# A change to a kernel

A Trainium2 kernel in Tile for eight cores. Each change is traced through the code before it is run; then its result is given, and at the end why.

## The inputs

From the reference program:

~~~python
D_MODEL = 1024
BATCH = 1
SEQ = 512
DEPTH = 1
N_HEADS = 8
N_KV = 2
GQ = N_HEADS // N_KV
HD = 64
Q_WIDTH = N_HEADS * HD
KV_WIDTH = N_KV * HD
WINDOW = 128
BLK = 128
N_FGROUPS = 4
FG_DIM = 128
F_WIDTH = N_FGROUPS * FG_DIM
N_BUCKETS = 32
MAX_DIST = 128
D_FF = 2816
EPS = 1e-6
NEG = -1e30
IN_WIDTH = Q_WIDTH + 2 * KV_WIDTH + F_WIDTH + 2 * D_MODEL
kernel_name = "hybrid_window_gqa_fnet_gated_macaron"
_drawn_inputs = setup_float32
def setup_float32(seed: int = 0) -> dict:
    key = jax.random.key(0)
    ks = jax.random.split(key, 20)
    f32 = jnp.float32
    def w(k, shape, fan_in):
        return jax.random.normal(k, shape, f32) * (fan_in ** -0.5)
    def gain(k, shape):
        return 1.0 + 0.02 * jax.random.normal(k, shape, f32)
    return {
        "x": jax.random.normal(ks[0], (BATCH, SEQ, D_MODEL), f32),
        "g_ffn1": gain(ks[1], (DEPTH, D_MODEL)),
        "w_up1": w(ks[2], (DEPTH, D_MODEL, 2 * D_FF), D_MODEL),
        "w_down1": w(ks[3], (DEPTH, D_FF, D_MODEL), D_FF),
        "g_mix": gain(ks[4], (DEPTH, D_MODEL)),
        "w_in": w(ks[5], (DEPTH, D_MODEL, IN_WIDTH), D_MODEL),
        "b_gate": 0.01 * jax.random.normal(ks[6], (DEPTH, 2 * D_MODEL), f32),
        "sink": 0.5 * jax.random.normal(ks[7], (DEPTH, N_HEADS), f32),
        "rel_bias": 0.5 * jax.random.normal(ks[8], (N_BUCKETS, N_HEADS), f32),
        "w_branch_a": w(ks[9], (DEPTH, Q_WIDTH, D_MODEL), Q_WIDTH),
        "w_branch_b": w(ks[10], (DEPTH, F_WIDTH, D_MODEL), F_WIDTH),
        "w_out": w(ks[11], (DEPTH, D_MODEL, D_MODEL), D_MODEL),
        "g_ffn2": gain(ks[12], (DEPTH, D_MODEL)),
        "w_up2": w(ks[13], (DEPTH, D_MODEL, 2 * D_FF), D_MODEL),
        "w_down2": w(ks[14], (DEPTH, D_FF, D_MODEL), D_FF),
        "g_final": gain(ks[15], (D_MODEL,)),
    }
def setup_float32(seed=0):
    import zlib
    import numpy as np
    out = dict(_drawn_inputs(seed))
    spreads = {}
    factors = {'g_ffn1': 6.11,
     'g_mix': 7.208,
     'b_gate': 64.0,
     'sink': 8.0,
     'g_ffn2': 7.717,
     'g_final': 8.168}
    for name, (base, spread) in spreads.items():
        noise = np.random.default_rng([zlib.crc32(name.encode()), seed]).standard_normal(out[name].shape)
        drawn = base * np.exp(spread * noise) if base else spread * noise
        out[name] = __import__('jax').numpy.asarray(drawn.astype(out[name].dtype))
    for name, factor in factors.items():
        out[name] = (out[name] * factor).astype(out[name].dtype)
    return out
def setup_inputs():
    return {k: jnp.asarray(v).astype(jnp.bfloat16) for k, v in setup_float32(0).items()}
~~~

## The kernel

This version passes the check below.

~~~python
import numpy as np
import ml_dtypes
import concourse.bass as bass
import concourse.tile as tile
from concourse import mybir
BF = mybir.dt.bfloat16
F32 = mybir.dt.float32
F16 = mybir.dt.float16
I32 = mybir.dt.int32
MAGIC = float(0x5F204000)
RS_R1, RS_B, RS_C0, RS_C3 = 2.0172807434242364, -1.3375883791519332, 1.765450589203098, -0.6877953664671215
ACT = mybir.ActivationFunctionType
ALU = mybir.AluOpType
AX = mybir.AxisListType
ENG = mybir.EngineType
ALL = ("core_a", "core_b", "hbm")
EPS = 1e-6
HID = 352
UPW = 2 * HID
ACTN = {(0, 1), (-1, 0), (-1, 1), (-1, 2), (-1, 3), (0, 2), (0, 3), (1, 0), (1, 1), (1, 2), (1, 3), (2, 1), (2, 2)}
def input_shard_spec():
    return {
        "w_down1": (None, ALL, None),
        "w_down2": (None, ALL, None),
        "w_branch_a": (None, None, ALL),
        "w_branch_b": (None, None, ALL),
        "w_out": (None, ALL, None),
    }
def _constants():
    p = np.arange(128)
    ident = np.eye(128)
    ones = np.full((128, 128), 1.0 / 1024)
    sel = (p[:, None] % 16 == np.arange(16)[None, :]).astype(np.float64)
    ang = 2 * np.pi * np.outer(p, p) / 128
    one = np.ones((128, 64))
    epsr = np.zeros((128, 128))
    epsr[0] = np.float32(EPS).astype(ml_dtypes.bfloat16).astype(np.float64)
    epsr[1] = EPS - epsr[0]
    cst = np.concatenate([ident, ones, 0.5 * sel, epsr, one, np.cos(ang), np.sin(ang), ident[::-1]], axis=1)
    s = np.arange(512)
    k1 = np.arange(257)
    k2 = np.arange(1, 256)
    a1 = 2 * np.pi * (np.outer(s, k1) % 512) / 512
    a2 = 2 * np.pi * (np.outer(s, k2) % 512) / 512
    dft = np.concatenate([np.cos(a1), np.sin(a2)], axis=1) / 256.0
    dft = dft.reshape(4, 128, 512).transpose(1, 0, 2).reshape(128, 2048)
    rel = np.arange(512) - 255
    n = np.abs(rel)
    half, max_exact = 16, 8
    n_safe = np.maximum(n, 1).astype(np.float32)
    large = max_exact + (np.log(n_safe / max_exact) / np.log(128 / max_exact) * (half - max_exact)).astype(np.int32)
    large = np.minimum(large, half - 1)
    bucket = (rel > 0).astype(np.int32) * half + np.where(n < max_exact, n, large)
    onehot = np.zeros((33, 512))
    for i in range(512):
        if n[i] <= 128:
            onehot[bucket[i], i] = 1.0
        else:
            onehot[32, i] = -1e30
    bf = lambda a: np.ascontiguousarray(a.astype(np.float32)).astype(ml_dtypes.bfloat16)
    return bf(cst), bf(dft), bf(onehot)
def kernel(tc, ins, outs):
    nc = tc.nc
    out = outs[0]
    cst_np, dft_np, oh_np = _constants()
    cst_d = nc.inline_tensor(cst_np, name="cst_tab")
    dft_d = nc.inline_tensor(dft_np, name="dft_tab")
    oh_d = nc.inline_tensor(oh_np, name="oh_tab")
    sync, act, dve, pe, pool = nc.sync, nc.scalar, nc.vector, nc.tensor, nc.gpsimd
    pid = sync.partition_id()
    from contextlib import ExitStack
    with ExitStack() as es:
        sb = es.enter_context(tc.sbuf_pool(name="sb", bufs=1))
        wk = es.enter_context(tc.sbuf_pool(name="wk", bufs=2))
        dr = es.enter_context(tc.tile_pool(name="dr", bufs=1, space=bass.MemoryType.DRAM))
        psA = es.enter_context(tc.psum_pool(name="psA", bufs=4))
        psD = es.enter_context(tc.psum_pool(name="psD", bufs=2))
        psS = es.enter_context(tc.psum_pool(name="psS", bufs=2))
        def mm_tile():
            return psA.tile([128, 512], F32, name="mm")
        def dn_tile():
            return psD.tile([128, 512], F32, name="dn")
        def sm_tile():
            return psS.tile([128, 512], F32, name="sm")
        xloc = sb.tile([64, 1024], BF, name="xloc")
        cst = sb.tile([128, 464], BF, name="cst")
        trg = sb.tile([128, 384], BF, name="trg")
        ident, ones = cst[:, 0:128], cst[:, 128:256]
        sel50, epsr, one = cst[:, 256:272], cst[0:2, 272:400], cst[0:2, 400:464]
        cosd, sind = trg[:, 0:128], trg[:, 128:256]
        g1b = sb.tile([8, 128], BF, name="g1b")
        gb = sb.tile([24, 128], BF, name="gb")
        gbg = sb.tile([2, 128], BF, name="gbg")
        wu = [sb.tile([128, 8 * UPW + 32], BF, name=f"wu{l}") for l in range(2)]
        wd = [sb.tile([128, 3, 1024], BF, name=f"wd{l}") for l in range(2)]
        wqk = sb.tile([128, 8, 128], BF, name="wqk")
        wvf = sb.tile([128, 8, 128], BF, name="wvf")
        wg = sb.tile([128, 2, 8, 128], BF, name="wg")
        wba = sb.tile([64, 8, 128], BF, name="wba")
        wbb = sb.tile([128, 4, 128], BF, name="wbb")
        wo = sb.tile([128, 1024], BF, name="wo")
        dft = sb.tile([128, 4, 512], BF, name="dft")
        oh = sb.tile([33, 512], BF, name="oh")
        rb = sb.tile([33, 1], BF, name="rb")
        skb = sb.tile([1, 1], BF, name="skb")
        scr = dr.tile([1, 512], BF, name="scr")
        bias = sb.tile([128, 384], BF, name="bias")
        brev = sb.tile([128, 384], BF, name="brev")
        w_in = ins["w_in"][0]
        def UPIECE(l, k, i, gated=False):
            v = wu[l][:, 0 : 8 * UPW].rearrange("p (c k f) -> p c k f", c=8, k=2)
            src = ins["w_up1" if l == 0 else "w_up2"][0].rearrange("(c p) (k f) -> p c k f", p=128, k=2)
            sl = slice(4 * i, 4 * i + 4)
            if gated:
                gate(v[0:1, 4 * i, k, 0:1])
            sync.dma_start(out=v[:, sl, k], in_=src[:, sl, k, bass.ds(pid * HID, HID)])
        def load_down(l, w):
            sync.dma_start(out=wd[l][:, 0:2, :], in_=w[0, 0:256].rearrange("(c p) f -> p c f", p=128))
            sync.dma_start(out=wd[l][0:96, 2, :], in_=w[0, 256:352])
        def load_in(dst, start, n):
            sync.dma_start(out=dst, in_=w_in[:, bass.ds(start, n)].rearrange("(c p) f -> p c f", p=128))
        def gate(t):
            dve.memset(t, 0.0)
        act.dma_start(out=cst[:], in_=cst_d[:, 0:464])
        act.dma_start(out=g1b[:], in_=ins["g_ffn1"][0].rearrange("(c p) -> c p", p=128))
        xr = ins["x"][0].rearrange("(j r) d -> j r d", j=4)
        sync.dma_start(out=xloc[:], in_=xr[:, bass.ds(pid * 16, 16), :])
        UPIECE(0, 0, 0)
        UPIECE(0, 0, 1)
        UPIECE(0, 1, 0)
        def SMALL():
            for i, g in enumerate(("g_mix", "g_ffn2", "g_final")):
                src = ins[g][0] if len(ins[g].shape) == 2 else ins[g][:]
                sync.dma_start(out=gb[8 * i : 8 * i + 8, :], in_=src.rearrange("(c p) -> c p", p=128))
            bg = ins["b_gate"][0].rearrange("(k r p) -> k r p", k=2, p=128)
            sync.dma_start(out=gbg[:], in_=bg[:, bass.ds(pid, 1), :].rearrange("k r p -> (k r) p"))
            sync.dma_start(out=rb[0:32, :], in_=ins["rel_bias"][:, bass.ds(pid, 1)])
            sync.dma_start(out=skb[:], in_=ins["sink"][:, bass.ds(pid, 1)])
            sync.dma_start(out=oh[:], in_=oh_d[:, :])
        def LOADS1():
            gate(wd[0][0:1, 0, 0:1])
            load_down(0, ins["w_down1"])
            sync.dma_start(out=trg[:], in_=cst_d[:, 464:848])
            sync.dma_start(out=wbb[:], in_=ins["w_branch_b"][0].rearrange("(c p) f -> p c f", p=128))
            SMALL()
            load_in(wqk[:, :, 0:64], pid * 64, 64)
            load_in(wqk[:, :, 64:128], (pid // 4) * 64 + 512, 64)
            load_in(wvf[:, :, 0:64], (pid // 4) * 64 + 640, 64)
            load_in(wvf[:, :, 64:128], pid * 64 + 768, 64)
            for h in range(2):
                sync.dma_start(out=dft[:, 2 * h : 2 * h + 2].rearrange("p c k -> p (c k)"), in_=dft_d[:, 1024 * h : 1024 * h + 1024])
        def GPIECE(k, h):
            gate(wg[0:1, k, 4 * h, 0:1])
            start = pid * 128 + (1280 + 1024 * k)
            src = w_in[:, bass.ds(start, 128)].rearrange("(c p) f -> p c f", p=128)
            sync.dma_start(out=wg[:, k, 4 * h : 4 * h + 4], in_=src[:, 4 * h : 4 * h + 4])
        def APIECE():
            gate(wba[0:1, 0, 0:1])
            sync.dma_start(out=wba[:], in_=ins["w_branch_a"][0].rearrange("(c p) f -> p c f", p=64))
        def OPIECE():
            gate(wo[0:1, 0:1])
            sync.dma_start(out=wo[:], in_=ins["w_out"][0])
        def WPIECE(h):
            w = ins["w_down2"]
            gate(wd[1][0:1, h, 0:1])
            n = 96 if h == 2 else 128
            sync.dma_start(out=wd[1][0:n, h, :], in_=w[0, h * 128 : h * 128 + n])
        hsrc = [[sb.tile([128, 128], F16, name=f"hs{s}{j}") for j in range(4)] for s in range(3)]
        hall = [[sb.tile([128, 8, 8, 16], F16, name=f"ha{s}{j}") for j in range(4)] for s in range(3)]
        rc = [[sb.tile([128, 1024], BF, name=f"rc{s}{j}") for j in range(4)] for s in range(3)]
        rt = sb.tile([128, 512], BF, name="rt")
        rtall = sb.tile([128, 8, 512], BF, name="rtall")
        ot = [sb.tile([64, 128], BF, name=f"ot{n}") for n in range(4)]
        otall = [sb.tile([64, 8, 128], BF, name=f"oa{n}") for n in range(4)]
        yall = [sb.tile([128, 1024], BF, name=f"yall{j}") for j in range(4)]
        shared = [t[:] for s in range(3) for t in hall[s] + rc[s]] + [rtall[:]] + [t[:] for t in otall] + [t[:] for t in yall]
        cc = es.enter_context(tc.collective(replica_groups=[list(range(8))], shared_outs=shared, sems=40))
        semi = iter(cc.sems)
        def gather(dst, src, pat, dst_ap=None):
            s = next(semi)
            dst_ap = dst[:] if dst_ap is None else dst_ap
            n = cc.remote_dma_broadcast_einops(dst_ap, src, remote_sem=s, repeat=pat)
            cc.wait_inc(s, n, acquire=[dst_ap])
        def gatherh(dst, src):
            gather(dst, src[:], "R p f -> S p R f", dst_ap=dst[:].rearrange("p r c q -> p r (c q)"))
        def scatter(dst, src):
            s = next(semi)
            n = cc.remote_dma_broadcast_einops(dst[:], src[:], remote_sem=s, rearrange="R (S q) f -> S (R q) f")
            cc.wait_inc(s, n, acquire=[dst[:]])
        es.enter_context(tc.manual_schedule(engines={ENG.PE, ENG.Activation, ENG.DVE, ENG.Pool, ENG.SP}))
        gT = sb.tile([128, 34], F32, name="gT")
        xT = sb.tile([128, 8, 64], F32, name="xT")
        dve.memset(wu[0][:, 8 * UPW :], 0.0)
        dve.memset(wu[1][:, 8 * UPW :], 0.0)
        dve.memset(rb[32:33, :], 1.0)
        warm = sb.tile([128, 512], BF, name="warm")
        dve.memset(warm[:], 0.0)
        zr = sb.tile([128, 32], BF, name="zr")
        zx = sb.tile([64, 32], BF, name="zx")
        ssel = sb.tile([128, 4, 32], F32, name="ssel")
        gfin = sb.tile([128, 256], BF, name="gfin")
        yTs = [sb.tile([128, 8, 32], BF, name=f"yT{j}") for j in range(3)]
        for zt in [zr[:], zx[32:64, :], ssel[:], gfin[:]] + [t[:] for t in yTs]:
            dve.memset(zt, 0.0)
        dum = sb.tile([1, 2], F32, name="dum")
        dve.memset(dum[:], 1.0)
        def rsq(m, n, nm):
            r = wk.tile([128, n], F32, name=nm)
            act.activation(r[:], m, ACT.Abs_reciprocal_sqrt, scale=RS_C3 * RS_C3)
            return r
        def RSQLOAD():
            act.activation(dum[:, 1:2], dum[:, 0:1], ACT.Abs_reciprocal_sqrt)
        def SILULOAD():
            act.activation(dum[:, 1:2], dum[:, 0:1], ACT.Silu)
        def EXPLOAD():
            act.activation(dum[:, 1:2], dum[:, 0:1], ACT.Exp)
        def rsqrt(m, n, nm):
            y = wk.tile([128, n], F32, name=nm + "y")
            t = wk.tile([128, n], F32, name=nm + "t")
            q = wk.tile([128, n], F32, name=nm + "q")
            dve.tensor_scalar(y[:].bitcast(I32), m.bitcast(I32), -0.5, MAGIC, op0=ALU.mult, op1=ALU.add)
            dve.tensor_tensor(t[:], y[:], y[:], op=ALU.mult)
            dve.tensor_tensor(t[:], t[:], m, op=ALU.mult)
            dve.scalar_tensor_tensor(q[:], t[:], RS_B, t[:], op0=ALU.add, op1=ALU.mult)
            dve.scalar_tensor_tensor(y[:], t[:], RS_R1, y[:], op0=ALU.subtract, op1=ALU.mult)
            dve.scalar_tensor_tensor(y[:], q[:], RS_C0, y[:], op0=ALU.add, op1=ALU.mult)
            return y
        def warmup(n, w=512):
            junk = sm_tile()
            for _ in range(n):
                pe.matmul(junk[:, 0:w], lhsT=warm[:, 0:128], rhs=warm[:, 0:w], start=True, stop=True)
        RSQLOAD()
        warmup(6)
        t = sm_tile()
        pe.matmul(t[:, 0:8], lhsT=g1b[:], rhs=ident[0:8, 0:8], start=True, stop=True)
        act.activation(gT[:, 0:8], t[:, 0:8], ACT.Copy, scale=RS_C3)
        x0 = sm_tile()
        for c in range(8):
            pe.matmul(x0[:, c * 16 : c * 16 + 16], lhsT=xloc[0:16, c * 128 : c * 128 + 128], rhs=ident[0:16, 0:16], start=True, stop=True)
        x0v = x0[:, 0:128].rearrange("p (c t) -> p c t", c=8)
        sq00 = sb.tile([128, 8, 16], BF, name="sq00")
        act.activation(sq00[:], x0v, ACT.Square)
        xp = mm_tile()
        for c in range(8):
            pe.matmul(xp[:, c * 64 : c * 64 + 64], lhsT=xloc[:, c * 128 : c * 128 + 128], rhs=ident[0:64, 0:64], start=True, stop=True)
        xpv = xp[:].rearrange("p (c t) -> p c t", c=8)
        ss0 = sm_tile()
        pe.matmul(ss0[:, 0:16], lhsT=epsr, rhs=one[:, 0:16], start=True, stop=False)
        for c in range(8):
            pe.matmul(ss0[:, 0:16], lhsT=ones, rhs=sq00[:, c, :], start=False, stop=(c == 7))
        rs0 = rsq(ss0[:, 0:16], 16, "rn")
        sq0 = sb.tile([128, 8, 64], BF, name="sq0")
        act.activation(sq0[:], xpv, ACT.Square)
        g8 = gT[:, 0:8].unsqueeze(2)
        gx00 = sb.tile([128, 8, 16], F32, name="gx00")
        dve.tensor_tensor(gx00[:], x0v, g8.to_broadcast([128, 8, 16]), op=ALU.mult)
        def hmul(dst, gx, rsb, s, j):
            if (s, j) in ACTN:
                dve.scalar_tensor_tensor(dst, gx, -1.0, rsb, op0=ALU.mult, op1=ALU.mult)
            else:
                dve.tensor_tensor(dst, gx, rsb, op=ALU.mult)
        def hput(j, gx, rs):
            hmul(hsrc[0][j][:].rearrange("p (c q) -> p c q", c=8), gx, rs.unsqueeze(1).to_broadcast([128, 8, 16]), -1, j)
            gatherh(hall[0][j], hsrc[0][j])
        hput(0, gx00[:], rs0[:])
        UPIECE(0, 1, 1, gated=True)
        ssp = sm_tile()
        pe.matmul(ssp[:, 0:64], lhsT=epsr, rhs=one, start=True, stop=False)
        for c in range(8):
            pe.matmul(ssp[:, 0:64], lhsT=ones, rhs=sq0[:, c, :], start=False, stop=(c == 7))
        rsr = rsq(ssp[:, 0:64], 64, "r0")
        act.activation(xT[:], xpv, ACT.Copy)
        SILULOAD()
        gx0 = sb.tile([128, 8, 64], F32, name="gx0")
        dve.tensor_tensor(gx0[:], xpv, g8.to_broadcast([128, 8, 64]), op=ALU.mult)
        warmup(4)
        for j in range(1, 4):
            hput(j, gx0[:, :, 16 * j : 16 * j + 16], rsr[:, 16 * j : 16 * j + 16])
        LOADS1()
        xres = [[xT[:, :, 16 * j : 16 * j + 16] for j in range(4)]]
        for s in range(3):
            xres.append([sb.tile([128, 8, 16], F32, name=f"xr{s}{j}")[:] for j in range(4)])
        hid = {}
        gu = {}
        def upmm(l, j, base):
            ha = hall[0 if l == 0 else 2][j]
            t = mm_tile()
            for h in range(3):
                for c in range(8):
                    o = c * UPW + base + h * 128
                    pe.matmul(t[:, h * 128 : h * 128 + 128], lhsT=wu[l][:, o : o + 128], rhs=ha[:, :, c, :], start=(c == 0), stop=(c == 7))
            return t
        def UPA(l, j):
            g = upmm(l, j, 0)
            a = wk.tile([128, 384], F32, name="ag")
            act.activation(a[:], g[:, 0:384], ACT.Silu)
            gu[l, j] = a
        def UPB(l, j):
            a = gu[l, j]
            u = upmm(l, j, HID)
            hd = wk.tile([128, 3, 128], BF, name="hd")
            dve.tensor_tensor(hd[:].rearrange("p h t -> p (h t)"), a[:], u[:, 0:384], op=ALU.mult)
            hid[l, j] = hd
        def evac_rs(s, j, tiles):
            pd = wk.tile([128, 1024], BF, name="pd")
            if s == 1 and j == 9:
                act.activation(pd[:, 0:512], tiles[0][:], ACT.Copy)
            else:
                dve.tensor_copy(pd[:, 0:512], tiles[0][:])
            act.activation(pd[:, 512:1024], tiles[1][:], ACT.Copy)
            scatter(rc[s][j], pd)
        def DOWN(l, j):
            hd = hid[l, j]
            tiles = []
            for half in range(2):
                t = dn_tile()
                for h in range(3):
                    k = 96 if h == 2 else 128
                    pe.matmul(t[:], lhsT=hd[0:k, h, :], rhs=wd[l][0:k, h, half * 512 : half * 512 + 512], start=(h == 0), stop=(h == 2))
                tiles.append(t)
            evac_rs(0 if l == 0 else 2, j, tiles)
        st = {}
        def SUM(s, j):
            t = sm_tile()
            for c in range(8):
                pe.matmul(t[:, c * 16 : c * 16 + 16], lhsT=rc[s][j][:, c * 128 : c * 128 + 128], rhs=sel50, start=True, stop=True)
            x1 = xres[s + 1][j]
            dve.tensor_tensor(x1, t[:, 0:128].rearrange("p (c q) -> p c q", c=8), xres[s][j], op=ALU.add)
            sq = wk.tile([128, 128], BF, name="sq")
            act.activation(sq[:].rearrange("p (c q) -> p c q", c=8), x1, ACT.Square)
            gx = wk.tile([128, 8, 16], F32, name="gx")
            gcol = gT[:, 8 * (s + 1) : 8 * (s + 1) + 8]
            dve.tensor_tensor(gx[:], x1, gcol.unsqueeze(2).to_broadcast([128, 8, 16]), op=ALU.mult)
            st[s, j] = (sq, gx)
        def NORMA(s, j):
            sq, gx = st[s, j]
            t = sm_tile()
            pe.matmul(t[:, 0:16], lhsT=epsr, rhs=one[:, 0:16], start=True, stop=False)
            for c in range(8):
                pe.matmul(t[:, 0:16], lhsT=ones, rhs=sq[:, c * 16 : c * 16 + 16], start=False, stop=(c == 7))
            st["r", s, j] = (rsq if (s, j) in ACTN else rsqrt)(t[:, 0:16], 16, "rn")
        def NORMB(s, j):
            rs, gx = st["r", s, j], st[s, j][1]
            rsb = rs[:].unsqueeze(1).to_broadcast([128, 8, 16])
            if s < 2:
                hmul(hsrc[s + 1][j][:].rearrange("p (c q) -> p c q", c=8), gx[:], rsb, s, j)
                gatherh(hall[s + 1][j], hsrc[s + 1][j])
            else:
                yT = yTs[j]
                hmul(yT[:, :, 0:16], gx[:], rsb, s, j)
                st["y", j] = yT
        def NORM(s, j):
            NORMA(s, j)
            NORMB(s, j)
        def TOKTAB():
            dve.tensor_copy(zr[:, 0:16], sel50)
            dve.tensor_copy(zx[32:64, 0:16], ident[32:64, 48:64])
            gf = ins["g_final"][:]
            for g in range(4):
                dve.tensor_scalar(ssel[:, g, 0:16], sel50, 1.0 / 512, None, op0=ALU.mult)
                sync.dma_start(out=gfin[32 * g : 32 * g + 16, :], in_=bass.AP(gf.tensor, gf.offset + 256 * g, [[0, 16], [1, 256]]))
        def DOWNL(l=1):
            hd = hid[l, 3]
            pd = wk.tile([128, 1024], BF, name="pd")
            for a, n, t in ((0, 512, dn_tile()), (512, 256, dn_tile()), (768, 256, mm_tile())):
                for h in range(3):
                    k = 96 if h == 2 else 128
                    pe.matmul(t[:, 0:n], lhsT=hd[0:k, h, :], rhs=wd[l][0:k, h, a : a + n], start=(h == 0), stop=(h == 2))
                if a == 512:
                    act.activation(pd[:, a : a + n], t[:, 0:n], ACT.Copy)
                else:
                    dve.tensor_copy(pd[:, a : a + n], t[:, 0:n])
                if a != 512:
                    sl = slice(0, 512) if a == 0 else slice(512, 1024)
                    scatter(rc[2 * l][3][:, sl], pd[:, sl])
        def TOK(k):
            if k == 0:
                at["tok"] = mm_tile()
            t = at["tok"]
            src, z, r = (xloc, zx, slice(32, 64)) if k == 0 else (rc[k - 1][3], zr, slice(0, 128))
            for g in range(4):
                pe.matmul(t[32 * g : 32 * g + 32, 0:256], lhsT=z[r], rhs=src[r, 256 * g : 256 * g + 256], start=(k == 0), stop=(k == 3))
        def put(j, y):
            sm, n = next(semi), 0
            for g in range(4):
                n += cc.remote_dma_broadcast_einops(yall[j][:, 256 * g : 256 * g + 256], y[32 * g : 32 * g + 16, :], remote_sem=sm, repeat="R q f -> S (R q) f")
            cc.wait_inc(sm, n, acquire=[yall[j][:]])
            sync.dma_start(out=out[0, 128 * j : 128 * j + 128, :], in_=yall[j][:])
        def TOKN():
            t = at["tok"][:, 0:256]
            jk = sb.tile([128, 256], BF, name="tokj")
            ssq = sb.tile([128, 1], F32, name="tokss")
            act.activation(jk[:], t, ACT.Square, accum_out=ssq[:])
            m = sm_tile()
            pe.matmul(m[:, 0:1], lhsT=epsr, rhs=one[:, 0:1], start=True, stop=False)
            pe.matmul(m[:, 0:1], lhsT=ssel[:].rearrange("p g q -> p (g q)"), rhs=ssq[:], start=False, stop=True)
            ri = sb.tile([128, 1], F32, name="tokri")
            act.activation(ri[:], m[:, 0:1], ACT.Abs_reciprocal_sqrt)
            y = sb.tile([128, 256], BF, name="toky")
            dve.scalar_tensor_tensor(y[:], t, ri[:], gfin[:], op0=ALU.mult, op1=ALU.mult)
            put(3, y)
        def FIN(j):
            yT = st["y", j]
            yq = wk.tile([128, 256], BF, name="yq")
            t = dn_tile()
            for i in range(2):
                for g in range(4):
                    pe.matmul(t[32 * g : 32 * g + 32, 128 * i : 128 * i + 128], lhsT=yT[:, 2 * g + i, :], rhs=ident, start=True, stop=True)
            dve.tensor_copy(yq[:], t[:, 0:256])
            put(j, yq)
        qT = sb.tile([64, 512], F16, name="qT")
        kT = sb.tile([64, 512], F16, name="kT")
        vf = sb.tile([128, 4, 128], BF, name="vf")
        at = {}
        ga = sb.tile([128, 2, 512], F32, name="ga")
        def ev(e, dst, src, scale=1.0):
            if e == "a":
                act.activation(dst, src, ACT.Copy, scale=scale)
            elif scale == 1.0:
                dve.tensor_copy(dst, src)
            else:
                dve.tensor_scalar(dst, src, scale, None, op0=ALU.mult)
        def zmm(j, w):
            ha = hall[1][j]
            t = mm_tile()
            for c in range(8):
                pe.matmul(t[:, 0:128], lhsT=w[:, c, :], rhs=ha[:, :, c, :], start=(c == 0), stop=(c == 7))
            return t
        def ZQ(j, e="d"):
            t = zmm(j, wqk)
            sl = slice(128 * j, 128 * j + 128)
            ev(e, qT[:, sl], t[0:64, 0:128], 0.125)
            ev(e, kT[:, sl], t[64:128, 0:128])
        def ZF(j, e="a"):
            t = zmm(j, wvf)
            vt = wk.tile([128, 128], BF, name="vft")
            ev(e, vt[:], t[:, 0:128])
            at["vt", j] = vt
        def ZV(j, e="a"):
            t = mm_tile()
            pe.matmul(t[:, 0:128], lhsT=at["vt", j][:], rhs=ident, start=True, stop=True)
            ev(e, vf[:, j, :], t[:, 0:128])
        def ZG(j, k, raw=False):
            t = zmm(j, wg[:, k])
            dst = ga[:, k, 128 * j : 128 * j + 128]
            if raw:
                dve.tensor_copy(dst, t[:, 0:128])
            else:
                act.activation(dst, t[:, 0:128], ACT.Tanh, bias=gT[:, 32 + k : 33 + k], scale=0.5)
        def ZT(j, ks=(0, 1)):
            for k in ks:
                dst = ga[:, k, 128 * j : 128 * j + 128]
                act.activation(dst, dst, ACT.Tanh, bias=gT[:, 32 + k : 33 + k], scale=0.5)
        scs = [sb.tile([128, 385], F32, name=f"sc{n}") for n in range(4)]
        pps = [sb.tile([128, 385], BF, name=f"pp{n}") for n in range(4)]
        dgs = [sb.tile([128, 128], BF, name=f"dg{n}") for n in range(4)]
        pts = [sb.tile([128, 384], BF, name=f"pt{n}") for n in range(4)]
        dens = sb.tile([128, 4], F32, name="dens")
        def rng(n):
            lo, hi = max(n - 1, 0), min(n + 2, 4)
            return lo, hi, (hi - lo) * 128, (lo - (n - 1)) * 128
        def SCA(n):
            lo, hi, w, b0 = rng(n)
            t = mm_tile()
            pe.matmul(t[:, 0:w], lhsT=qT[:, n * 128 : n * 128 + 128], rhs=kT[:, lo * 128 : hi * 128], start=True, stop=True)
            sc = scs[n]
            mx = sb.tile([128, 1], F32, name=f"mx{n}")
            dve.tensor_tensor_reduce(sc[:, 1 : 1 + w], t[:, 0:w], bias[:, b0 : b0 + w], scale=1.0, scalar=sc[:, 0:1], op0=ALU.add, op1=ALU.max, accum_out=mx[:])
            nm = sb.tile([128, 1], F32, name=f"nm{n}")
            dve.tensor_scalar(nm[:], mx[:], -1.0, None, op0=ALU.mult)
            at["nm", n] = nm
        def SCB(n):
            lo, hi, w, b0 = rng(n)
            act.activation(pps[n][:, 0 : 1 + w], scs[n][:, 0 : 1 + w], ACT.Exp, bias=at["nm", n][:], accum_out=dens[:, n : n + 1])
        def SC2(n):
            rd = wk.tile([128, 1], F32, name="rd")
            dve.reciprocal(rd[:], dens[:, n : n + 1])
            dve.tensor_scalar(dgs[n][:], ident, rd[:], None, op0=ALU.mult)
        def PVT(n):
            lo, hi, w, b0 = rng(n)
            t = mm_tile()
            for i in range(hi - lo):
                pe.matmul(t[:, i * 128 : i * 128 + 128], lhsT=pps[n][:, 1 + i * 128 : 129 + i * 128], rhs=dgs[n][:], start=True, stop=True)
            act.activation(pts[n][:, 0:w], t[:, 0:w], ACT.Copy)
        def PVM(n):
            lo, hi, w, b0 = rng(n)
            t = mm_tile()
            for i in range(hi - lo):
                pe.matmul(t[0:64, 0:128], lhsT=vf[:, lo + i, 0:64], rhs=pts[n][:, i * 128 : i * 128 + 128], start=(i == 0), stop=(i == hi - lo - 1))
            dve.tensor_copy(ot[n][:], t[0:64, 0:128])
            gather(otall[n], ot[n][:], "R d t -> S d R t")
        def TABLES():
            t = sm_tile()
            pe.matmul(t[:, 0:2], lhsT=gbg[:], rhs=ident[0:2, 0:2], start=True, stop=True)
            act.activation(gT[:, 32:34], t[:, 0:2], ACT.Copy, scale=0.5)
            t = sm_tile()
            pe.matmul(t[:, 0:24], lhsT=gb[0:24, :], rhs=ident[0:24, 0:24], start=True, stop=True)
            act.activation(gT[:, 8:32], t[:, 0:24], ACT.Copy, scale=RS_C3)
            t = mm_tile()
            pe.matmul(t[0:1, :], lhsT=rb[:], rhs=oh[:], start=True, stop=True)
            bt = sb.tile([1, 512], BF, name="bt")
            act.activation(bt[:], t[0:1, :], ACT.Copy)
            sync.dma_start(out=scr[:], in_=bt[:])
            flat = scr[:].rearrange("a b -> (a b)")
            toep = bass.AP(flat.tensor, flat.offset, [[1, 128], [1, 384]])
            sync.dma_start(out=brev[:], in_=toep)
            one1 = sb.tile([1, 128], BF, name="one1")
            dve.memset(one1[:], 1.0)
            t = sm_tile()
            pe.matmul(t[:, 0:1], lhsT=one1[:], rhs=skb[:], start=True, stop=True)
            for n in range(4):
                dve.tensor_copy(scs[n][:, 0:1], t[:, 0:1])
        def BIAS():
            t = mm_tile()
            pe.matmul(t[:, 0:384], lhsT=trg[:, 256:384], rhs=brev[:], start=True, stop=True)
            act.activation(bias[:], t[:, 0:384], ACT.Copy)
        wcs = sb.tile([128, 2, 8, 128], BF, name="wcs")
        def WFOLD():
            for k, m in ((0, cosd), (1, sind)):
                for h in range(2):
                    t = mm_tile()
                    for r in range(4):
                        pe.matmul(
                            t[64:128, r * 128 : r * 128 + 128],
                            lhsT=m[:, (r % 2) * 64 : (r % 2) * 64 + 64],
                            rhs=wbb[:, 2 * h + r // 2, :],
                            start=True,
                            stop=True,
                        )
                    dst = wcs[64:128, k, 4 * h : 4 * h + 4].rearrange("p g f -> p (g f)")
                    act.activation(dst, t[64:128, :], ACT.Copy)
        rd_ps = {}
        def RD(j):
            if j == 0:
                rd_ps[0], rd_ps[1] = dn_tile(), dn_tile()
            for h in range(2):
                t = rd_ps[h]
                pe.matmul(t[64:128, 0:256], lhsT=vf[:, j, 64:128], rhs=dft[:, j, 256 * h : 256 * h + 256], start=(j == 0), stop=(j == 3))
            if j == 3:
                act.activation(rt[64:128, 0:256], rd_ps[0][64:128, 0:256], ACT.Copy)
                dve.tensor_copy(rt[64:128, 256:512], rd_ps[1][64:128, 0:256])
                gather(rtall, rt[64:128, :], "R d t -> S d R t", dst_ap=rtall[64:128])
        yqn = sb.tile([128, 257], F32, name="yqn")
        dve.memset(yqn[:, 0:1], 0.0)
        dve.memset(yqn[:, 256:257], 0.0)
        def YB(h):
            n = 257 - 2 * h
            ty = mm_tile()
            for r in range(8):
                pe.matmul(ty[:, 0:n], lhsT=wcs[64:128, h, r, :], rhs=rtall[64:128, r, 257 * h : 257 * h + n], start=(r == 0), stop=(r == 7))
            if h == 0:
                at["yp"] = ty
            else:
                act.activation(yqn[:, 1:256], ty[:, 0:255], ACT.Copy)
        m2 = sb.tile([128, 512], BF, name="m2")
        m1 = sb.tile([128, 512], BF, name="m1")
        def YM(h):
            yb = wk.tile([128, 256], F32, name="yb")
            yp = at["yp"]
            if h == 0:
                dve.tensor_tensor(yb[:], yp[:, 0:256], yqn[:, 0:256], op=ALU.subtract)
            else:
                dve.tensor_tensor(yb[:], yp[:, 256:0:-1], yqn[:, 256:0:-1], op=ALU.add)
            sl = slice(256 * h, 256 * h + 256)
            dve.scalar_tensor_tensor(m2[:, sl], ga[:, 1, sl], 1.0, yb[:], op0=ALU.add, op1=ALU.mult)
        def BA(j):
            t = dn_tile()
            for q in range(8):
                pe.matmul(t[:, 0:128], lhsT=wba[:, q, :], rhs=otall[j][:, q, :], start=(q == 0), stop=(q == 7))
            sl = slice(128 * j, 128 * j + 128)
            dve.scalar_tensor_tensor(m1[:, sl], ga[:, 0, sl], 1.0, t[:, 0:128], op0=ALU.add, op1=ALU.mult)
        def WO1(j):
            sl = slice(128 * j, 128 * j + 128)
            at["wo", j] = (mm_tile(), mm_tile())
            for half in range(2):
                pe.matmul(at["wo", j][half][:], lhsT=m1[:, sl], rhs=wo[:, half * 512 : half * 512 + 512], start=True, stop=False)
        def WO2(j):
            sl = slice(128 * j, 128 * j + 128)
            for half in range(2):
                pe.matmul(at["wo", j][half][:], lhsT=m2[:, sl], rhs=wo[:, half * 512 : half * 512 + 512], start=False, stop=True)
            evac_rs(1, j, at["wo", j])
        def W(n=1):
            warmup(n)
        UPA(0, 0)
        UPB(0, 0)
        UPA(0, 1)
        UPB(0, 1)
        DOWN(0, 0)
        UPA(0, 2)
        WFOLD()
        TABLES()
        GPIECE(0, 0)
        GPIECE(0, 1)
        UPIECE(1, 0, 0, True)
        UPB(0, 2)
        SUM(0, 0)
        DOWN(0, 1)
        NORM(0, 0)
        GPIECE(1, 0)
        UPA(0, 3)
        GPIECE(1, 1)
        UPIECE(1, 0, 1, True)
        UPB(0, 3)
        RSQLOAD()
        SUM(0, 1)
        DOWN(0, 2)
        NORM(0, 1)
        DOWNL(0)
        ZQ(0)
        SUM(0, 2)
        ZF(0)
        NORMA(0, 2)
        ZG(0, 0, True)
        NORMB(0, 2)
        SUM(0, 3)
        ZQ(1)
        NORMA(0, 3)
        EXPLOAD()
        NORMB(0, 3)
        ZF(1)
        APIECE()
        OPIECE()
        UPIECE(1, 1, 0, True)
        ZG(0, 1, True)
        ZV(0)
        ZQ(2)
        BIAS()
        ZV(1)
        SCA(0)
        SCB(0)
        ZF(2)
        SCA(1)
        SCB(1)
        ZQ(3)
        SC2(0)
        ZF(3)
        ZV(2)
        SCA(2)
        SCB(2)
        RD(0)
        RD(1)
        RD(2)
        SCA(3)
        ZV(3)
        SCB(3)
        SC2(1)
        PVT(0)
        RD(3)
        PVM(0)
        PVT(1)
        SC2(2)
        ZG(1, 0)
        PVM(1)
        PVT(2)
        SC2(3)
        ZG(1, 1)
        PVM(2)
        PVT(3)
        ZT(0)
        ZG(2, 0)
        PVM(3)
        ZG(2, 1)
        ZG(3, 0)
        ZG(3, 1)
        YB(1)
        RSQLOAD()
        BA(0)
        BA(1)
        WO1(0)
        YB(0)
        YM(0)
        UPIECE(1, 1, 1, True)
        WO2(0)
        BA(2)
        YM(1)
        WO1(1)
        WO2(1)
        BA(3)
        WPIECE(0)
        WO1(2)
        WO2(2)
        SUM(1, 0)
        WPIECE(1)
        WO1(3)
        WO2(3)
        NORM(1, 0)
        WPIECE(2)
        W()
        SUM(1, 1)
        NORM(1, 1)
        W(2)
        SUM(1, 2)
        NORM(1, 2)
        W()
        UPA(1, 0)
        SUM(1, 3)
        NORM(1, 3)
        SILULOAD()
        UPB(1, 0)
        UPA(1, 1)
        UPB(1, 1)
        TOKTAB()
        DOWN(1, 0)
        UPA(1, 2)
        UPB(1, 2)
        SUM(2, 0)
        DOWN(1, 1)
        NORM(2, 0)
        UPA(1, 3)
        RSQLOAD()
        FIN(0)
        SUM(2, 1)
        UPB(1, 3)
        NORMA(2, 1)
        DOWN(1, 2)
        NORMB(2, 1)
        DOWNL()
        FIN(1)
        TOK(0)
        SUM(2, 2)
        TOK(1)
        NORMA(2, 2)
        TOK(2)
        NORMB(2, 2)
        TOK(3)
        FIN(2)
        TOKN()
~~~

## The check

Each version is built for the chip and then run in the instruction-level simulator with its race detector on. The run must end, and the outputs must be finite and agree with the reference within bounds. A version can fail by a data race, a semaphore race, a deadlock, NaN or inf, wrong values, a read of memory that it has not written, or a refusal by the build. The simulator fills memory that was never written with NaN and refuses most reads of bytes that still belong to an earlier tile. Tile gives a tile its slot at its first write; tiles of one tag take their slots in the order in which the code first writes them, while other ready work may be reordered; a deadlock over slots is found when the kernel is built.

## Change 1, to the kernel above

~~~diff
--- before.py
+++ after.py
@@ -492,10 +492,10 @@
         def TABLES():
             t = sm_tile()
             pe.matmul(t[:, 0:2], lhsT=gbg[:], rhs=ident[0:2, 0:2], start=True, stop=True)
-            act.activation(gT[:, 32:34], t[:, 0:2], ACT.Copy, scale=0.5)
+            dve.tensor_scalar(gT[:, 32:34], t[:, 0:2], 0.5, None, op0=ALU.mult)
             t = sm_tile()
             pe.matmul(t[:, 0:24], lhsT=gb[0:24, :], rhs=ident[0:24, 0:24], start=True, stop=True)
-            act.activation(gT[:, 8:32], t[:, 0:24], ACT.Copy, scale=RS_C3)
+            dve.tensor_scalar(gT[:, 8:32], t[:, 0:24], RS_C3, None, op0=ALU.mult)
             t = mm_tile()
             pe.matmul(t[0:1, :], lhsT=rb[:], rhs=oh[:], start=True, stop=True)
             bt = sb.tile([1, 512], BF, name="bt")
@@ -545,7 +545,7 @@
         dve.memset(yqn[:, 256:257], 0.0)
         def YB(h):
             n = 257 - 2 * h
-            ty = mm_tile()
+            ty = dn_tile() if h == 0 else mm_tile()
             for r in range(8):
                 pe.matmul(ty[:, 0:n], lhsT=wcs[64:128, h, r, :], rhs=rtall[64:128, r, 257 * h : 257 * h + n], start=(r == 0), stop=(r == 7))
             if h == 0:
@@ -601,6 +601,7 @@
         GPIECE(1, 1)
         UPIECE(1, 0, 1, True)
         UPB(0, 3)
+        BIAS()
         RSQLOAD()
         SUM(0, 1)
         DOWN(0, 2)
@@ -610,70 +611,69 @@
         SUM(0, 2)
         ZF(0)
         NORMA(0, 2)
-        ZG(0, 0, True)
         NORMB(0, 2)
         SUM(0, 3)
         ZQ(1)
         NORMA(0, 3)
         EXPLOAD()
         NORMB(0, 3)
-        ZF(1)
         APIECE()
         OPIECE()
-        UPIECE(1, 1, 0, True)
-        ZG(0, 1, True)
+        ZF(1)
+        ZG(0, 0, True)
         ZV(0)
         ZQ(2)
-        BIAS()
+        SCA(0)
+        ZF(2)
+        SCB(0)
+        SCA(1)
         ZV(1)
-        SCA(0)
-        SCB(0)
-        ZF(2)
-        SCA(1)
         SCB(1)
         ZQ(3)
+        ZF(3)
+        SCA(2)
         SC2(0)
-        ZF(3)
+        SCB(2)
         ZV(2)
-        SCA(2)
-        SCB(2)
+        SCA(3)
+        UPIECE(1, 1, 0, True)
         RD(0)
         RD(1)
-        RD(2)
-        SCA(3)
         ZV(3)
         SCB(3)
+        RD(2)
         SC2(1)
+        ZG(0, 1)
+        RD(3)
         PVT(0)
-        RD(3)
+        ZG(1, 0)
+        SC2(2)
         PVM(0)
         PVT(1)
-        SC2(2)
-        ZG(1, 0)
+        ZG(1, 1)
         PVM(1)
+        SC2(3)
         PVT(2)
-        SC2(3)
-        ZG(1, 1)
+        ZG(2, 0)
         PVM(2)
         PVT(3)
-        ZT(0)
-        ZG(2, 0)
+        ZG(2, 1)
         PVM(3)
-        ZG(2, 1)
+        ZT(0, (0, ))
         ZG(3, 0)
+        YB(1)
         ZG(3, 1)
-        YB(1)
         RSQLOAD()
         BA(0)
         BA(1)
-        WO1(0)
         YB(0)
         YM(0)
+        WO1(0)
+        WO1(1)
+        WO2(0)
         UPIECE(1, 1, 1, True)
-        WO2(0)
+        YM(1)
         BA(2)
-        YM(1)
-        WO1(1)
         WO2(1)
         BA(3)
         WPIECE(0)
@@ -685,13 +685,13 @@
         WO2(3)
         NORM(1, 0)
         WPIECE(2)
-        W()
+        W(2)
         SUM(1, 1)
         NORM(1, 1)
-        W(2)
+        W(3)
         SUM(1, 2)
         NORM(1, 2)
-        W()
+        W(2)
         UPA(1, 0)
         SUM(1, 3)
         NORM(1, 3)
~~~

### Trace

1. The diff, in order:
 - TABLES: `gT[:, 32:34]` and `gT[:, 8:32]` are written by `dve.tensor_scalar` from `sm` PSUM instead of by ACT.
 - YB: `ty` for h=0 moves from tag `mm` (4 slots) to tag `dn` (2 slots).
 - BIAS moves up to just after `UPB(0, 3)`; it touches `trg`, `brev`, `bias` and one `mm` tile.
 - Attention section: ZG, ZF, ZV, SCA, SCB, SC2, RD, PVT and PVM are reordered. `ZG(0, 1)` loses `raw`, and `ZT(0)` becomes `ZT(0, (0, ))`. `UPIECE(1, 1, 0, True)` moves later.
 - Branch section: `YB(1)` goes before `ZG(3, 1)`. The order becomes YB(0), YM(0), WO1(0), WO1(1), WO2(0), UPIECE, YM(1), BA(2), WO2(1).
 - Warmups: W(2), W(3), W(2) replace W(), W(2), W().

2. TABLES operands. `dve.tensor_scalar(gT[:, 32:34], t[:, 0:2], 0.5, None, op0=ALU.mult)` has one PSUM input, an fp32 immediate and an fp32 SBUF output. The Trainium skill's PSUM page lets VectorE read PSUM and limits it to one PSUM tensor input, so the form is legal. The values equal those of a scaled Copy: 0.5 times the bias and RS_C3 times the gains. The sign of RS_C3 is still present, so the -1.0 in `hmul` keeps its meaning.

3. TABLES order. The readers of the columns of `gT` that TABLES writes are `gcol` in SUM (DVE, from `SUM(0, 0)`) and the Tanh bias (ACT, from `ZG(0, 1)`). Both come after TABLES. Does moving the writer to DVE lose a wait? The tiles are tracked, so Tile puts a semaphore between the DVE write and each reader. The three `sm` tiles take slots a, b, a, and the third waits for the DVE read of the first, which is earlier in DVE order. Closed.

4. BIAS early. Is `brev` written before it is read? TABLES issues `sync.dma_start(out=scr[:], in_=bt[:])` and then `out=brev[:]`. Both precede the GPIECE and UPIECE loads on the SP queue, and TABLES precedes BIAS. `trg` is loaded in LOADS1. DRAM tile `scr` has a tracked write and read. An early BIAS only makes PE wait for a DMA whose own producers (`rb`, `oh`, ACT `bt`) are earlier. Its `mm` tile is evacuated at once by ACT. No cycle.

5. Tag `vft` in `wk` has two slots. Write order: ZF(0) slot 0, ZF(1) slot 1, ZF(2) slot 0, ZF(3) slot 1. ZF(2)'s write needs `ZV(0)` finished, and the new list has ZF(1), ZG(0,0), ZV(0), ZQ(2), SCA(0), ZF(2). ZF(3) needs `ZV(1)`, which stands after SCA(1) and before SCB(1), ZQ(3), ZF(3). Both releases precede the wait in program order. Closed.

6. Scores, by producer:
 - SCA(0): `rng` gives lo=0, hi=2, so it needs kT 0:256 from ZQ(0) and ZQ(1). Both are earlier.
 - SCA(1): hi=3, needs ZQ(2), earlier.
 - SCA(2): lo=1, hi=4, needs ZQ(3), which is two entries before it.
 - SCA(3): kT 256:512, present.
 - Each SCB(n) follows SCA(n), and each SC2(n) follows SCB(n): SC2(0) after SCB(0), SC2(2) well after SCB(2), SC2(3) after SCB(3).
 
 `bias` is written by then. `scs[n][:, 0:1]` comes from TABLES. `rd` has two slots and is consumed inside SC2.

7. RD and PV. RD(0) and RD(1) follow ZV(0) and ZV(1). RD(2) follows ZV(2), which is before SCA(3). RD(3) follows ZV(3). The two `dn` tiles stay open from RD(0) to RD(3). Does another `dn` tile open between? The entries there are ZV, SCB, SC2 and ZG, all on `mm` or no PSUM, so the accumulation banks are not shared. PVT(0) follows SC2(0), PVT(1) follows SC2(1), PVT(2) follows SC2(2) and PVT(3) follows SC2(3). PVM(1) reads vf 0..2 and PVM(2) reads vf 1..3, all written.

8. Gates. `ZG(0, 0, True)` stores raw k=0, and `ZT(0, (0, ))` applies Tanh to k=0 once. `ZG(0, 1)` without raw applies Tanh directly to k=1. A second Tanh on k=1 would be a value fault, but ks is `(0, )` only. `wg[:, 1]` is loaded by GPIECE(1, ·), far earlier. ZT(0) is before BA(0), which reads `ga[:, 0, 0:128]`. YM(0) reads `ga[:, 1, 0:256]`, from ZG(0,1) and ZG(1,1). Closed.

9. Slots in the branch section. The `dn` order is BA(0), BA(1), YB(0), BA(2), BA(3). After the two RD tiles, say BA(0) slot 0, BA(1) slot 1, YB(0) slot 0, BA(2) slot 1, BA(3) slot 0. YB(0) waits for BA(0)'s `m1` write, which is earlier. BA(3) waits for `YM(1)`, the last reader of `at["yp"]`, which is before BA(2). The tile is 512 wide and n=257 fits.

 The `mm` order is ZG(3,0), YB(1), ZG(3,1), then WO1(0) two and WO1(1) two. The last four fill all four slots. Does any `mm` tile open before WO2(0) frees two? WO2(0), UPIECE, YM(1), BA(2), WO2(1) and BA(3) open none. WO1(2) comes after both WO2(0) and WO2(1) have been evacuated by `evac_rs`. This would have been a deadlock if YB(0) or a third WO1 stood in between; it does not.

10. Operands of WO. WO1(1) reads `m1[:, 128:256]`, from BA(1), earlier. WO2(0) and WO2(1) read `m2` 0:256 from YM(0). WO2(2) reads 256:384 from YM(1). YM(0) and YM(1) read `yqn`, written by YB(1) before YB(0), with its edge columns memset.

11. Remote traffic. Semaphores come from `next(semi)` in program order. RD(3)'s gather still precedes PVM(0..3), then scatters of WO2(0..3), so the sequence and the count are unchanged and the same on every core. YB(1) makes PE wait on all cores' RD(3), which every core sends earlier. `pd` has two slots, and its use order is unchanged.

12. UPIECE gates. `UPIECE(1, 1, 0, True)` and `UPIECE(1, 1, 1, True)` each do a DVE memset and then an SP DMA on `wu[1]`, before `UPA(1, 0)`. No reader of `wu[1]` precedes them. The SP queue holds nothing after them that an earlier instruction needs.

13. Warmups. `W(3)` opens one `sm` tile with three matmuls, each `start=True`, on the written `warm` tile. Nothing reads the junk, and the release needs only PE. Closed.

14. Weighing. No fault was found. The riskiest new access is YB(0)'s `dn` tile held across four live `mm` tiles; `YM(1)` standing before `BA(2)` and `BA(3)` closes it, as does the absence of any `mm` tile between WO1(1) and WO2(1). The forecast is a pass.

Verdict before the run: it passes the check (chance of passing: 93 in 100).

### Result

The version passed the check.

## Why change 1 passed

A near version deadlocked:

~~~text
concourse.bass_interp.DeadlockException: Deadlock detected!
Tile mm_1151 (needed by I-1153, InstMatmult from kernel.py::576) is waiting for a slot of tag 'mm' (without tag= or offset=, a tile's tag is its name) of pool 'psA' (bufs=4); all of that tag's slots are held by mm_1134, mm_1146, mm_1147, mm_1150.
If the tiles on a line above must be live at the same time, raise bufs= for their tag or give some of them another tag.
Core 0, ins I-1154, InstMatmult from kernel.py::580 deadlocked waiting for instruction I-1153, InstMatmult from kernel.py::576 to start in instruction I-1154
[cut]
~~~

From that version to this one:

~~~diff
--- before.py
+++ after.py
@@ -546,5 +546,5 @@
         def YB(h):
             n = 257 - 2 * h
-            ty = mm_tile()
+            ty = dn_tile() if h == 0 else mm_tile()
             for r in range(8):
                 pe.matmul(ty[:, 0:n], lhsT=wcs[64:128, h, r, :], rhs=rtall[64:128, r, 257 * h : 257 * h + n], start=(r == 0), stop=(r == 7))
~~~

The easiest place to break is the stretch where two WO1 calls run back to back. `WO1(0)` and `WO1(1)` each hold a pair from `at["wo", j] = (mm_tile(), mm_tile())`, which is all four slots of `psA`. `WO2(0)` and its `evac_rs` must run before any slot frees. Between `WO1(0)` and `WO2(0)` only `WO1(1)` opens `mm` tiles, and no earlier `mm` tile has a reader that stands after `WO2(0)`, so the four slots suffice.

The line that keeps this right is `ty = dn_tile() if h == 0 else mm_tile()`. The result of `YB(0)` lives until `YM(1)`, which is written after `WO2(0)`.

With `ty = mm_tile()` that result is a fifth live `mm` tile. The message shows four tiles holding the tag, likely `mm_1134` from `YB(0)`, `mm_1146` and `mm_1147` from `WO1(0)`, and `mm_1150` from `WO1(1)`. `mm_1151` then waits, and I-1154, likely in `WO2(0)`, waits behind I-1153 on PE. `YM(1)` follows the DVE copy of `WO2(0)` on DVE, so no slot is ever freed.

In `psD`, `YB(0)` needs only the slot of `BA(0)`, and `BA(3)` reuses it after `YM(1)`. The rule comes from the code and the message. In the kernel before the change, `WO2(0)` and `YM(1)` both preceded `WO1(1)`, so three slots were enough.

On a chip. No chip run of this version is shown, and a pass in the simulator leaves that open.

The trace in hindsight. The forecast was right. Step 9 decided it: it counted the four `mm` tiles of `WO1(0)` and `WO1(1)` and checked that `BA(3)` takes YB(0)'s `dn` slot only after `YM(1)`. Its aside on `YB(0)` standing "in between" is false for this version, whose `YB(0)` takes a `dn` slot and would fill no `mm` slot there. It also misses the near run, where `YB(0)` on `mm` stands ahead of `WO1(0)` and still holds one of the four slots.

One more statement is false. Step 4 says "Both precede the GPIECE and UPIECE loads on the SP queue"; four UPIECE loads of `wu[0]` are issued before `TABLES()`, and the `wu[1]` pieces and the GPIECE loads follow. The finding of step 4 stands. The pass settles the build's slot question and, in the simulator, the reordered reads.

To carry over. When accumulation tiles are issued earlier in a fixed engine order, count every live tile of their tag up to the first release, including a result whose last reader stands behind that release. A tile moved to another tag needs the same count there.
